# A change to a kernel

A Trainium2 kernel in raw Bass. Each change is traced through the code before it is run; then its result is given, and at the end why.

## The inputs

From the reference program:

~~~python
D_MODEL = 1024
BATCH = 1
SEQ = 512
DEPTH = 1
GRID_W = 64
CTX_LEN = 256
N_MIXERS = 2
RMS_EPS = 1e-6
HG_HEADS = 8
HG_KDIM = D_MODEL // HG_HEADS
HG_VDIM = D_MODEL // HG_HEADS
HG_CHUNK = 64
N_HG = (DEPTH + N_MIXERS - 1) // N_MIXERS
S5_GROUP = 16
S5_GROUPS = D_MODEL // S5_GROUP
S5_STATE = 64
S5_EIG_MAX = -1e-4
S5_DT_MIN = 1e-3
S5_DT_MAX = 1e-1
N_S5 = DEPTH // N_MIXERS
N_EXPERTS = 32
TOP_K = 4
D_FF = D_MODEL
SWIGLU_ALPHA = 1.702
SWIGLU_LIMIT = 7.0
MOE_BLOCK = 128
kernel_name = "hybrid_hgrn2_s5_moe_prefix_dit"
F32 = jnp.float32
_drawn_inputs = setup_inputs
def setup_inputs(seed: int = 0) -> dict:
    key = jax.random.key(seed)
    keys = iter(jax.random.split(key, 40))
    def normal(shape, scale):
        return jax.random.normal(next(keys), shape, F32) * scale
    def gain(shape):
        return 1.0 + normal(shape, 0.02)
    d, g, p, gc = D_MODEL, S5_GROUPS, S5_STATE, S5_GROUP
    n_idx = jnp.arange(p, dtype=F32)
    return {
        "x": normal((BATCH, SEQ, d), 1.0),
        "c": normal((BATCH, d), 1.0),
        "ctx": normal((BATCH, CTX_LEN, d), 1.0),
        "c_ctx": normal((d,), 1.0),
        "mod_w": normal((DEPTH, d, 6 * d), d ** -0.5),
        "mod_b": normal((DEPTH, 6 * d), 0.02),
        "norm1_g": gain((DEPTH, d)),
        "norm2_g": gain((DEPTH, d)),
        "hg_w_in": normal((N_HG, d, 5 * d), d ** -0.5),
        "hg_lb_logits": normal((N_HG + 1, 2, d), 0.1),
        "hg_norm_g": gain((N_HG, d)),
        "hg_w_out": normal((N_HG, d, d), d ** -0.5),
        "s5_a_re": -0.5 + normal((N_S5, 2, g, p), 0.01),
        "s5_a_im": math.pi * n_idx + normal((N_S5, 2, g, p), 0.01),
        "s5_log_dt": jax.random.uniform(next(keys), (N_S5, 2, g), F32, math.log(S5_DT_MIN), math.log(S5_DT_MAX)),
        "s5_b_re": normal((N_S5, g, p, gc), (2 * gc) ** -0.5),
        "s5_b_im": normal((N_S5, g, p, gc), (2 * gc) ** -0.5),
        "s5_c_re": normal((N_S5, 2, g, gc, p), p ** -0.5),
        "s5_c_im": normal((N_S5, 2, g, gc, p), p ** -0.5),
        "s5_d": normal((N_S5, d), 1.0),
        "s5_w_glu": normal((N_S5, d, 2 * d), d ** -0.5),
        "s5_b_glu": normal((N_S5, 2 * d), 0.02),
        "router_w": normal((DEPTH, d, N_EXPERTS), d ** -0.5),
        "router_b": normal((DEPTH, N_EXPERTS), 0.01),
        "moe_w1": normal((DEPTH, N_EXPERTS, d, 2 * D_FF), d ** -0.5),
        "moe_b1": normal((DEPTH, N_EXPERTS, 2 * D_FF), 0.02),
        "moe_w2": normal((DEPTH, N_EXPERTS, D_FF, d), D_FF ** -0.5),
        "moe_b2": normal((DEPTH, N_EXPERTS, d), 0.02),
        "final_g": gain((d,)),
    }
def setup_inputs(seed=0):
    import zlib
    import numpy as np
    out = dict(_drawn_inputs(seed))
    spreads = {}
    factors = {'ctx': 3.467,
     'hg_lb_logits': 5.943,
     'router_b': 2.955,
     'moe_b1': 6.654,
     'moe_b2': 8.0,
     'final_g': 2.726}
    for name, (base, spread) in spreads.items():
        noise = np.random.default_rng([zlib.crc32(name.encode()), seed]).standard_normal(out[name].shape)
        drawn = base * np.exp(spread * noise) if base else spread * noise
        out[name] = jnp.asarray(drawn.astype(out[name].dtype))
    for name, factor in factors.items():
        out[name] = (out[name] * factor).astype(out[name].dtype)
    return out
~~~

## The kernel

This version passes the check below. Parts that the changes do not touch are left out, as marked.

~~~python
import numpy as np
import concourse.bass as bass
from concourse import mybir
from contextlib import ExitStack
F32 = mybir.dt.float32
BF16 = mybir.dt.bfloat16
I32 = mybir.dt.int32
U32 = mybir.dt.uint32
F32R = mybir.dt.float32r
ALU = mybir.AluOpType
ACT = mybir.ActivationFunctionType
AX_X = mybir.AxisListType.X
P = 128
D = 1024
DK = D // P
LAT, CTX = 512, 256
TOK = LAT + CTX
LT, CT, TT = LAT // P, CTX // P, TOK // P
CH = 64
NCH = LAT // CH
E, TOPK = 32, 4
FF = 1024
G = 32
QT = P // G
# ... lines 25 to 33 left out
W1C, W2C = DK, DK // 2
# ... lines 35 to 38 left out
H = DK
class Steps:
    def __init__(self, engine, sem):
        self.engine, self.sem, self.count, self.base = engine, sem, 0, 0
    def mark(self, ins):
        ins.then_inc(self.sem, 1)
        self.count += 1
        return self.count
    def wait(self, count=None):
        self.engine.wait_ge(self.sem, self.base + (self.count if count is None else count))
    def link(self, ins):
        self.mark(ins)
        self.wait()
def build(nc, x, c, ctx_in, c_ctx, mod_w, mod_b, norm1_g, norm2_g, hg_w_in, hg_lb_logits, hg_norm_g,
          hg_w_out, router_w, router_b, moe_w1, moe_b1, moe_w2, moe_b2, final_g, out):
# ... lines 54 to 60 stand in the diff
        place = {}
        def sb(name, shape, dt=F32):
            place[name] = -(-nc.sbuf_base // 32) * 32
            return stack.enter_context(nc.sbuf_tensor(name, shape, dt))
        def sem(name):
            return stack.enter_context(nc.semaphore(name))
        arena = sb("arena", [P, 24576])
        x_sb = sb("x_sb", [P, LT, D])
        aT_t = sb("aT_t", [P, DK * TOK])
        xv_t = sb("xv_t", [P, TT * D])
        ring_t = sb("ring_t", [P, 4096])
        ogT = sb("ogT", [P, DK, LAT])
        rows2 = sb("rows2", [P, 2 * D])
        mwc = arena[:, 0:16384].rearrange("p (k n) -> p k n", k=DK)
        w_sq = arena[:, 16384:24576].rearrange("p (k n) -> p k n", k=DK)
        aT_ctx = rows2[:, :].rearrange("p (k t) -> p k t", k=DK)
        f_sb = aT_t[:, 0:LT * D].rearrange("p (i n) -> p i n", i=LT)
        xv = xv_t[:, :].rearrange("p (i n) -> p i n", i=TT)
        wh = ring_t[:, :].rearrange("p (s k n) -> p s k n", s=4, k=DK)
# ... lines 80 to 89 left out
        qs, sgq, sgg, gs = (take(LAT) for _ in range(4))
        pm = [take(LAT).rearrange("p (a t) -> p a t", a=LT) for _ in range(2)]
        st = [take(NCH * P).rearrange("p (c v) -> p c v", c=NCH) for _ in range(2)]
        koT = [take(TOK).rearrange("p (i k) -> p i k", i=TT) for _ in range(2)]
# ... lines 94 to 111 stand in the diff
        stat = sb("stat", [P, 16])
        rst = sb("rst", [P, 16])
# ... lines 114 to 119 left out
        ones = sb("ones", [P, P])
        tri = sb("tri", [P, P])
        tri16, ones16 = sb("tri16", [P, P], BF16), sb("ones16", [P, P], BF16)
        msk16 = sb("msk16", [P, LT, E], BF16)
        res = sb("res", [P, 2, TOK], BF16)
# ... lines 125 to 131 stand in the diff
        rb_row = sb("rb_row", [P, E])
# ... lines 133 to 136 left out
        lg = rtake(LT * E).rearrange("p (i e) -> p i e", i=LT)
# ... lines 138 to 168 left out
        row_n = [sb(f"row_n{i}", [P, 1], U32) for i in range(2)]
# ... lines 170 to 175 stand in the diff
        tab_nf = rtake(NBT)[0:1]
# ... lines 177 to 186 left out
        seq_c, lim_c, side, off_c = (side_c[:, i:i + 1] for i in range(4))
# ... lines 188 to 194 stand in the diff
        B1_AT, B2_AT = (5, 6, 7, 10, 11, 2, 3, 4), (0, 1, 8, 9)
# ... lines 196 to 202 left out
        wv_hi, wv_lo = at_place("wv_hi", "arena", 0, DK * D), at_place("wv_lo", "arena", DK * D, DK * D)
# ... lines 204 to 212 left out
        g2_row, fin_row = arena[:, 20480:21504], arena[:, 21504:22528]
        sq_out = arena[:, 22528:23552]
        ps = [stack.enter_context(nc.psum_tensor(f"ps{i}", [P, 512], F32)) for i in range(8)]
        def w1_slot(par, pos):
            return w1a[:, (pos + 2) % W1C, :] if par == 0 else big_b[:, B1_AT[pos], :]
        def w2_slot(par, m, a):
            return w2a[:, 2 * m + a, :] if par == 0 else big_b[:, B2_AT[m], a * D:(a + 1) * D]
        names = """lbx_ok lbe_ok dve_gla dve_ew fin_s ld_vec ld_x ld_ctx ld_wout ld_rw ld_rows ld_mb consts pool_s dve_s act_s
        vecs_ps cols_ok c_sig csil_ok mod_ps mod_ok stdev_ok xn_ok xT_ps aT_lat_ok aT_ctx_ok
        v_ps v_ev_a v_ev_d ah_ok al_ok wvh_ok wvl_ok whh_ok whl_ok gm_ok
# ... lines 223 to 244 stand in the diff
        w_in_s = hg_w_in.rearrange("(k p) n -> p k n", p=P)
# ... lines 246 to 248 left out
        def _(sp):
            row = 0
# ... lines 251 to 258 left out
            for k in range(DK):
                sp.dma_start(mwc[:, k, :], mod_w[k * P:(k + 1) * P, 0:2 * D]).then_inc(ld_a1[k], 16)
            sp.wait_ge(S["stdev_ok"], 1)
            for k in range(4):
                sp.dma_start(w_sq[:, 2 * k:2 * k + 2, :],
                             hg_w_in[2 * k * P:2 * (k + 1) * P, D:2 * D].rearrange("(a p) n -> p a n", p=P)
                             ).then_inc(ld_a2[k], 16)
# ... lines 266 to 309 stand in the diff
            def load_w2(par, e, k):
                to = w2a[:, 2 * k:2 * k + 2, :] if par == 0 else \
# ... lines 312 to 330 stand in the diff
            for pos in range(3, 5):
                load_w1(1, 1, pos)
# ... lines 333 to 339 left out
            with sp.Fori(0, n_pairs) as i:
                for par in range(2):
# ... lines 342 to 357 left out
                    with sp.If(new_next):
                        for k in range(W2C):
                            sp.wait_ge(S["w2_used"], i * (2 * W2C) + (par * W2C + k + 1))
                            load_w2(1 - par, e_next, k)
                    with sp.Else():
                        for k in range(W2C):
                            sp.wait_ge(S["w2_used"], i * (2 * W2C) + (par * W2C + k + 1))
                            sp.sem_inc(ld_w2[1 - par][k], 16)
# ... lines 366 to 372 stand in the diff
            for i in range(LT):
                sp.dma_start(ygat[:, i], yrows.rearrange("(k i p) n -> i p k n", k=TOPK, p=P)[i]
                             ).then_inc(gath[i], 16)
            for i in range(LT):
                sp.wait_ge(S["fin_ok"], i + 1)
                sp.dma_start(out[i * P:(i + 1) * P, :], hx[:, i, :]).then_inc(S["out_st"], 16)
            sp.wait_ge(S["out_st"], 16 * LT)
        @block.gpsimd
        def _(pool):
            me = Steps(pool, S["pool_s"])
# ... lines 383 to 404 left out
            me.wait()
            pool.tensor_copy(mk[:, :, :, :], mkf).then_inc(S["consts"], 1)
            for side_n, order in enumerate(STREAM):
                for n, rank in enumerate(order):
# ... lines 409 to 415 stand in the diff
                      channel_multiplier=0, allow_small_or_imprecise_dtypes=True).then_inc(S["consts"], 1)
            pool.iota(slot_io[:, :].rearrange("p (q t) -> p q t", q=QT), pattern=[[0, QT], [1, G]], base=0,
                      channel_multiplier=0, allow_small_or_imprecise_dtypes=True).then_inc(S["consts"], 1)
            pool.iota(thr, pattern=[[G, LAT // G]], base=0, channel_multiplier=0,
                      allow_small_or_imprecise_dtypes=True).then_inc(S["consts"], 1)
# ... lines 421 to 484 left out
        def _(act):
            me = Steps(act, S["act_s"])
# ... lines 487 to 492 left out
            for n, i in enumerate((*range(CT, TT), *range(CT))):
                if i == 0:
                    act.wait_ge(S["ld_ctx"], 16)
                src = xv[:, i, :] if i < CT else x_sb[:, i - CT, :]
# ... lines 497 to 513 left out
            def split_hi(h, s):
                act.wait_ge(ld_wh[s], 16 * h + 16)
                if not (isinstance(h, int) and h == 0):
                    act.wait_ge(sec_done[s], h)
                A(wh_hi[s][:, :].rearrange("p (k n) -> p k n", k=DK), wh[:, s], ACT.Copy).then_inc(S["whh_ok"], 1)
            act.wait_ge(S["wvl_ok"], DK)
            for s in range(4):
# ... lines 521 to 527 stand in the diff
                me.base, me.count = base + per_head * h, 0
                act.wait_ge(S["zc_ps"], h + 1)
                if prev is not None:
# ... lines 531 to 595 left out
            act.sem_inc(S["rs_ok"], 1)
# ... lines 597 to 599 left out
            head(H - 1, 1, False)
            evac_koT(H)
            read_o(H)
# ... lines 603 to 614 stand in the diff
                if i:
                    me.wait()
                me.mark(A(aT_t[:, 5120:6144], x_sb[:, i, :], ACT.Square, accum_out=stat[:, 8 + i:9 + i]))
                me.wait()
                A(rst[:, 8 + i:9 + i], stat[:, 8 + i:9 + i], ACT.Sqrt, bias=eps_t[:, :],
                  scale=1.0 / D).then_inc(S["stdev2_ok"], 1)
# ... lines 621 to 665 left out
        def _(dve):
            V = nc.vector
            me = Steps(dve, S["dve_s"])
# ... lines 669 to 684 left out
            dve.sem_inc(S["lbx_ok"], 1)
            dve.wait_ge(S["stdev_ok"], 1)
            me.link(V.reciprocal(rst[:, 0:TT], rst[:, 0:TT]))
            for i in range(TT):
                src = xv[:, i, :] if i < CT else x_sb[:, i - CT, :]
# ... lines 690 to 716 left out
            for k in range(DK):
                V.tensor_tensor(aTc_lo[k][:, :], aT_ctx[:, k, :], aTc_hi[:, k * CTX:(k + 1) * CTX].bitcast(F32),
                                ALU.subtract).then_inc(S["al_ok"], 1)
            def split_lo(h, s):
                dve.wait_ge(S["whh_ok"], 4 * h + (s + 1))
                V.tensor_tensor(wh_lo[s][:, :].rearrange("p (k n) -> p k n", k=DK), wh[:, s],
                                wh_hi[s][:, :].bitcast(F32).rearrange("p (k n) -> p k n", k=DK),
                                ALU.subtract).then_inc(S["whl_ok"], 1)
            for s in range(4):
# ... lines 726 to 732 stand in the diff
            me.link(V.tensor_tensor(hd[:, 0:2], hd[:, 2:4], hd[:, 6:8], ALU.mult))
            me.mark(V.tensor_scalar(hd[:, 2:4], hd[:, 0:2], -1.0, 1.0, ALU.mult, ALU.add))
            me.mark(V.tensor_scalar(hd[:, 4:6], hd[:, 0:2], 1.0, None, ALU.subtract))
# ... lines 736 to 738 left out
            dve.wait_ge(S["consts"], 5)
# ... lines 740 to 744 left out
            me.mark(V.tensor_scalar(side16[:, 0:1], side, -1.0, 1.0, ALU.mult, ALU.add))
# ... lines 746 to 755 stand in the diff
                for d in range(2):
# ... lines 757 to 760 left out
            def states(h1):
                gla.base, gla.count = 17 * (h1 - 1), 0
                dve.wait_ge(S["b_ps"], h1)
                for d in range(2):
                    first = 0 if d == 0 else NCH - 1
# ... lines 766 to 782 left out
                V.tensor_tensor(ogT[:, ho, :], osb, gs, ALU.mult).then_inc(S["og_ok"], 1)
            def decays(h, d):
# ... lines 785 to 800 left out
                V.tensor_scalar(ko[d][:, 0:CTX], bc[d][:, 0:CTX], -1.0, bc[d][:, il:il + 1],
                                ALU.mult, ALU.add).then_inc(S["bo_ok"], 1)
            def head(h, prev, split):
                ew.base, ew.count = 6 * h, 0
                V.tensor_copy(hc[:, :], hcols[:, bass.ds(h, 1), :].squeeze(1)).then_inc(S["hc_ok"], 1)
                if split:
                    split_lo(h + 1, 0)
                if prev is not None:
# ... lines 809 to 814 stand in the diff
                    states(h)
                dve.wait_ge(S["g_sig"], h + 1)
                V.tensor_tensor(sgg, ps[0][:, :], sgg, ALU.mult).then_inc(S["gm_ok"], 1)
# ... lines 818 to 830 left out
                V.tensor_copy(gs, sgg).then_inc(S["gs_ok"], 1)
                for d in range(2):
                    dve.wait_ge(S["exp_ok"], 2 * h + (d + 1))
                    ew.wait()
                    V.tensor_tensor(qe[d], qe[d], qs, ALU.mult)
                    V.tensor_tensor(ke[d], ke[d], sgk[d][:, CTX:TOK], ALU.mult)
                    V.tensor_tensor(lfq[d][:, CTX:TOK], lfq[d][:, CTX:TOK], qs, ALU.mult)
# ... lines 838 to 843 stand in the diff
                head(h, h - 1, True)
            head(H - 1, H - 2, False)
            consume_scores(H)
            states(H)
            gate(H, H - 1)
# ... lines 849 to 909 stand in the diff
            me.wait()
            for i in range(LT):
                me.mark(V.max_index(i8[:, i, :], v8[:, i, :], lg[:, i, :]))
            me.wait()
            me.mark(V.tensor_copy(i8f, i8))
            V.tensor_tensor(ew4, v8[:, :, 0:TOPK], v8[:, :, 0:1].broadcast_to([P, LT, TOPK]),
                            ALU.subtract).then_inc(S["e_v_ok"], 1)
# ... lines 917 to 1016 left out
            dve.sem_inc(S["ring_free"], 1)
# ... lines 1018 to 1035 left out
            me = Steps(dve, S["fin_s"])
# ... lines 1037 to 1050 left out
                V.tensor_tensor(hx[:, i, :], hx[:, i, :], y0, ALU.add).then_inc(S["fin_sq"], 1)
# ... lines 1052 to 1055 left out
        def _(pe):
            mm, tr = nc.tensor.matmul, nc.tensor.transpose
# ... lines 1058 to 1083 left out
            def two_parts(bank, th, tl, mh, ml, start, stop):
                mm(bank, th, mh, start=start, stop=False)
                mm(bank, th, ml, start=False, stop=False)
                return mm(bank, tl, mh, start=False, stop=stop)
            def v_half(n, k):
                i = v_tile[n // 2]
                wc = slice(k * D + (n % 2) * 512, k * D + (n % 2) * 512 + 512)
                if i < CT:
                    th = aTc_hi[:, k * CTX + i * P:k * CTX + (i + 1) * P]
                    tl = aTc_lo[k][:, i * P:(i + 1) * P]
# ... lines 1094 to 1102 stand in the diff
                    transpose_xn(k + 1)
                pe.wait_ge(S["al_ok"], k + 1)
                pe.wait_ge(S["wvl_ok"], k + 1)
                for n in range(4):
# ... lines 1107 to 1119 stand in the diff
                pe.wait_ge(S["whl_ok"], 4 * h + (s + 1))
                for k in range(DK):
                    kc, tc = slice(k * P, (k + 1) * P), slice(k * LAT, (k + 1) * LAT)
# ... lines 1123 to 1125 left out
            def scores(h1):
                pe.wait_ge(S["ew_ok"], h1)
                pe.wait_ge(S["rs_ok"], 2 * h1 - 1)
                for d in range(2):
                    for ch in range(NCH):
                        r = slice((ch % 2) * CH, (ch % 2) * CH + CH)
                        cs = slice(ch * CH, (ch + 1) * CH)
                        col = d * 256 + (ch // 2) * CH
                        mm(ps[4][r, col:col + CH], ke[d][:, cs], qe[d][:, cs], start=True, stop=True)
                for d in range(2):
                    for n in range(LT):
                        tr(ps[5 if d == 0 else 7][:, n * P:(n + 1) * P], ko[d][:, CTX + n * P:CTX + (n + 1) * P],
                           ident[:, :])
                    for n in range(CT):
                        last = tr(ps[6][:, (d * CT + n) * P:(d * CT + n + 1) * P], ko[d][:, n * P:(n + 1) * P],
                                  ident[:, :])
                last.then_inc(S["a_ps"], 1)
            def outer(h1, zc_seen):
                pe.wait_ge(S["koT_ok"], h1)
                pe.wait_ge(S["pm_ok"], h1)
                pe.wait_ge(S["zc_sig"], zc_seen)
                for d in range(2):
                    for i in range(CT):
                        mm(ps[4][:, d * P:(d + 1) * P], koT[d][:, i, :], v_h[:, i, :], start=(i == 0),
                           stop=(i == CT - 1))
                    for ch in range(NCH):
                        if ch == (NCH - 1 if d == 0 else 0):
                            continue
                        r = slice((ch % 2) * CH, (ch % 2) * CH + CH)
                        bank = ps[(5, 6)[ch % 2] if d == 0 else (7, 2)[ch % 2]]
                        last = mm(bank[:, (ch // 2) * P:(ch // 2 + 1) * P], koT[d][r, CT + ch // 2, :],
                                  v_h[r, CT + ch // 2, :], start=True, stop=True)
                last.then_inc(S["b_ps"], 1)
            def outputs(h1):
                pe.wait_ge(S["st_ok"], h1)
                for d in range(2):
                    for n in range(LT):
                        mm(ps[5][:, n * P:(n + 1) * P], v_h[:, CT + n, :], pm[d][:, n, :],
                           start=(d == 0 and n == 0), stop=False, skip_group_check=True)
                for d in range(2):
                    for ch in range(NCH):
                        last = mm(ps[5][:, ch * CH:(ch + 1) * CH], st[d][:, ch, :],
                                  lfq[d][:, CTX + ch * CH:CTX + (ch + 1) * CH], start=False,
                                  stop=(d == 1 and ch == NCH - 1), skip_group_check=True)
                last.then_inc(S["o_ps"], 1)
            def sum_squares(h1):
                pe.wait_ge(S["sq_ok"], h1)
                mm(ps[6][:, :], ones[:, :], sq, start=True, stop=True).then_inc(S["ss_ps"], 1)
            def head(h, prev, pending=False):
                if prev is not None:
                    pe.wait_ge(S["zc_sig"], h)
                for s in range(2):
                    pe.wait_ge(S["whl_ok"], 4 * h + (s + 1))
                    for k in range(DK):
                        kc = slice(k * P, (k + 1) * P)
                        last = two_parts(ps[2][:, s * CTX:(s + 1) * CTX], wh_hi[s][:, kc], wh_lo[s][:, kc],
# ... lines 1182 to 1187 stand in the diff
                section(h, 0, ps[0], S["zf_ps"])
                if prev is not None:
                    pe.wait_ge(S["zb_sig"], h)
# ... lines 1191 to 1202 left out
            pe.wait_ge(S["al_ok"], 2 * DK)
            head(0, None)
            head(1, 1)
# ... lines 1206 to 1276 stand in the diff
            last.then_inc(S["tab_ps"], 1)
# ... lines 1278 to 1311 left out
            pe.sem_inc(S["w2_used"], W2C)
# ... lines 1313 to 1374 left out
~~~

## The check

Each version is built for the chip and then run in the instruction-level simulator with its race detector on. The run must end, and the outputs must be finite and agree with the reference within bounds. A version can fail by a data race, a semaphore race, a deadlock, NaN or inf, wrong values, a read of memory that it has not written, or a refusal by the build. The simulator fills memory that was never written with NaN and refuses most reads of bytes that still belong to an earlier tile.

## Change 1, to the kernel above

~~~diff
--- before.py
+++ after.py
@@ -54,7 +54,7 @@
     frows = nc.dram_tensor("frows", [LAT, D], F32, kind="Internal").ap()
     yrows = nc.dram_tensor("yrows", [TOPK * LAT, D], F32, kind="Internal").ap()
     hrows = nc.dram_tensor("hrows", [LAT, D], F32, kind="Internal").ap()
-    g2d = nc.dram_tensor("g2d", [1, D], F32, kind="Internal").ap()
+    mrows = nc.dram_tensor("mrows", [4, D], F32, kind="Internal").ap()
     fquarters = frows.rearrange("r (q n) -> (r q) n", q=QT)
     yquarters = yrows.rearrange("r (q n) -> (r q) n", q=QT)
     with ExitStack() as stack:
@@ -94,18 +94,16 @@
         v_h = take(TOK).rearrange("p (i v) -> p i v", i=TT)
         assert at[0] <= 16384
         osb, sq = rows2[:, 0:LAT], rows2[:, LAT:2 * LAT]
-        g1_row, sh2_row, G2_row = (arena[:, i * D:(i + 1) * D] for i in range(3))
-        modq = arena[:, 4 * D:5 * D]
-        mbq, n2q = xv_t[:, 4 * D:5 * D], xv_t[:, 5 * D:6 * D]
+        g1_row, sh2_row, G2_row = (arena[:, 20480 + i * D:20480 + (i + 1) * D] for i in range(3))
+        modq = rows2[:, D:2 * D]
+        mod_s = [ogT[:, 4 * n:4 * n + 4, :] for n in range(2)]
+        mbq, n2q = ogT[:, 0:2, :].rearrange("p a t -> p (a t)"), ogT[:, 2:4, :].rearrange("p a t -> p (a t)")
         x_flat = x_sb[:, :, :].rearrange("p i n -> p (i n)")
-        mw_slot = [0, 1, 2, 3, 0, 1, 3, 0]
-        mw_buf = [ring_t[:, :], aT_t[:, 0:4 * D], x_flat, xv_t[:, 0:4 * D]]
-        mw_of = [mw_buf[s] for s in mw_slot]
-        mw_nth = [mw_slot[:k + 1].count(mw_slot[k]) for k in range(DK)]
+        wo = [ring_t[:, :].rearrange("p (k n) -> p k n", k=DK),
+              arena[:, 16384:20480].rearrange("p (k n) -> p k n", k=DK)]
         cols = sb("cols", [P, 112])
         csil = sb("csil", [P, DK, 2])
         QD = 32
-        csb = rows2[:, D:D + DK * QD].rearrange("p (k m) -> p k m", k=DK)
         sc16 = sb("sc16", [P, 16])
         modc = sb("modc", [P, 16, 2])
         G1 = sb("G1", [P, DK, 2])
@@ -125,7 +123,6 @@
         mk = sb("mk", [P, 2, LT, CH], mybir.dt.uint8)
         mkf = xv_t[:, 2048:2048 + 512].rearrange("p (d a t) -> p d a t", d=2, a=LT)
         rw = sb("rw", [P, DK, E])
-        ed_t = ogT[0:E, 0, 0:E]
         c32 = rw[:, :, :]
         modt = x_flat[:, 7 * LAT:8 * LAT]
         junk2 = arena[:, 16384:16384 + D]
@@ -170,6 +167,7 @@
         row_s = [sb(f"row_s{i}", [P, 1], U32) for i in range(2)]
         wk = sb("wk", [P, LT, TOPK])
         bef = sb("bef", [P, NBT])
+        ed_t = bef[0:E, 0:E]
         tab_e = sb("tab_e", [1, NBT], I32)
         tab_l, tab_new = (nc.alloc_sbuf_tensor_at(n, [1, NBT], I32, offset=place["res"] + 4 * NW + 4 * i * NBT)
                           for i, n in enumerate(("tab_l", "tab_new")))
@@ -188,7 +186,7 @@
         pmod = sb("pmod", [P, 1])
         sel = [sb(f"sel{i}", [96, G], BF16) for i in range(2)]
         bias3 = sb("bias3", [96, 3 * FF], BF16)
-        b_raw = arena[0:96, 8 * D:8 * D + 3 * FF]
+        b_raw = xv_t[0:96, 0:3 * FF]
         w1a = arena[:, 0:16384].rearrange("p (k n) -> p k n", k=DK)
         w2a = arena[:, 16384:24576].rearrange("p (k n) -> p k n", k=DK)
         big_b = nc.alloc_sbuf_tensor_at("big_b", [P, 12, 2 * FF], F32, offset=place["x_sb"])
@@ -223,22 +221,25 @@
         zc_ps zf_ps zb_ps q_ps g_ps a_ps b_ps o_ps ss_ps
         zc_sig zf_sig zb_sig q_sig g_sig qs_ok gs_ok koT_ok pm_ok st_ok o_ev sq_ok rs_ok og_ok
         hc_ok lnf_ok b_ok bm_ok bo_ok exp_ok ew_ok
-        csb_ok mod_used modq_ok bias_ok rows_ps rows_a rows_d yo_ps h_ok stdev2_ok f_ok fT_ps fT_a fT_d lg_ps
+        mod_used modr_ok modq_ok bias_ok yo_ps h_ok stdev2_ok f_ok fT_ps fT_a fT_d lg_ps
         e_v_ok e_w_ok msk_ok tab_ps row_ok tab_ok
         frow_st pt_ok xi_ps idx_ok rows_ok go xt_ps xta_ok xtb_ok z_ps sig_ok act_ok at_ps at_ok y_ok
-        w1_used w2_used sel_ok ld_br ring_free h_st g2_st y0_ok arena_free fin_sq fin_std fin_ok out_st""".split()
+        w1_used w2_used sel_ok ld_br ring_free h_st mrow_st ld_mrow y0_ok arena_free fin_sq fin_std fin_ok out_st""".split()
         S = {n: sem(n) for n in names}
         ld_a1 = [sem(f"ld_a1_{k}") for k in range(DK)]
         ld_a2 = [sem(f"ld_a2_{k}") for k in range(4)]
         ld_wh = [sem(f"ld_wh{s}") for s in range(4)]
         sec_done = [S["zf_ps"], S["zb_ps"], S["q_ps"], S["g_ps"]]
-        ld_mod = [sem(f"ld_mod{s}") for s in range(4)]
+        ld_mod = [sem(f"ld_mod{s}") for s in range(2)]
         gath = [sem(f"gath{i}") for i in range(LT)]
         ld_w1 = [ld_a1, [sem(f"ld_b1_{k}") for k in range(DK)]]
         ld_w2 = [ld_a2, [sem(f"ld_b2_{k}") for k in range(4)]]
         ld_xg = [sem(f"ld_xg{i}") for i in range(2)]
         y_st = [sem(f"y_st{i}") for i in range(2)]
         v_tile = (*range(CT, TT), *range(CT))
+        V_BANK = (0, 1, 2, 3, 4, 5, 0, 1, 2, 3, 4, 5)
+        V_AFTER = (0, 0, 0, 0, 0, 0, 0, 1, 2, 3, 4, 5)
+        YO_BANK = (1, 3, 0, 2, 4, 7, 5, 6)
         block = stack.enter_context(nc.Block())
         vecs = ring_t[0:112, 0:P]
         SEC = [2, 3, 0, 4]
@@ -266,44 +267,48 @@
             sp.wait_ge(S["vecs_ps"], 1)
             for s in range(4):
                 sp.dma_start(wh[:, s], w_in_s[:, :, SEC[s] * D:SEC[s] * D + P]).then_inc(ld_wh[s], 16)
-            with sp.Fori(1, H) as h:
-                for s in range(4):
-                    sp.wait_ge(S["whl_ok"], h * 4 + (s - 3))
-                    sp.dma_start(wh[:, s], w_in_s[:, :, bass.ds((h - 1) * P + (SEC[s] * D + P), P)]).then_inc(ld_wh[s], 16)
-            def load_mod(k):
-                sp.dma_start(mw_of[k], mod_w[k * P:(k + 1) * P, 2 * D:6 * D]).then_inc(ld_mod[mw_slot[k]], 16)
-            sp.wait_ge(S["whl_ok"], 4 * H)
-            sp.dma_start(rw[:, :, :], router_w.rearrange("(k p) e -> p k e", p=P)).then_inc(S["ld_rw"], 16)
-            sp.dma_start(rb_row[:, :], router_b.partition_broadcast(P)).then_inc(S["ld_rw"], 16)
-            load_mod(0)
+            def load_mod(m):
+                k, n = m // 2, m % 2
+                src = mod_w[k * P:(k + 1) * P, 2 * D:6 * D].rearrange("p (q n t) -> p q n t", q=QT, n=2)
+                sp.dma_start(mod_s[n], src[:, :, n, :]).then_inc(ld_mod[n], 16)
+            sp.wait_ge(S["al_ok"], DK)
+            for m in range(14):
+                if m >= 2:
+                    sp.wait_ge(S["mod_used"], m - 1)
+                load_mod(m)
             for s in range(4):
-                sp.wait_ge(sec_done[s], H)
-            load_mod(1)
-            load_mod(2)
-            for kw in range(DK):
-                sp.dma_start(w_sq[:, kw, :], hg_w_out[kw * P:(kw + 1) * P, :]).then_inc(S["ld_wout"], 16)
-            sp.wait_ge(S["gs_ok"], H)
-            load_mod(3)
+                sp.wait_ge(S["whl_ok"], s + 1)
+                sp.dma_start(wh[:, s], w_in_s[:, :, SEC[s] * D + P:SEC[s] * D + 2 * P]).then_inc(ld_wh[s], 16)
+            for m in range(14, 16):
+                sp.wait_ge(S["mod_used"], m - 1)
+                load_mod(m)
+            sp.wait_ge(S["mod_used"], 16)
             for q in range(4):
                 sp.dma_start(mbq[q * QD:(q + 1) * QD, :], mod_b[(2 + q) * D:(3 + q) * D].partition_broadcast(QD)
                              ).then_inc(S["ld_mb"], 16)
             sp.dma_start(n2q[2 * QD:3 * QD, :], norm2_g.partition_broadcast(QD)).then_inc(S["ld_mb"], 16)
-            sp.wait_ge(S["mod_used"], 1)
-            load_mod(4)
-            sp.wait_ge(S["mod_used"], 2)
-            load_mod(5)
-            sp.wait_ge(S["mod_used"], 4)
-            load_mod(6)
+            with sp.Fori(2, H) as h:
+                for s in range(4):
+                    sp.wait_ge(S["whl_ok"], h * 4 + (s - 3))
+                    sp.dma_start(wh[:, s], w_in_s[:, :, bass.ds((h - 1) * P + (SEC[s] * D + P), P)]).then_inc(ld_wh[s], 16)
+            sp.wait_ge(S["whl_ok"], 4 * H)
+            sp.dma_start(rw[:, :, :], router_w.rearrange("(k p) e -> p k e", p=P)).then_inc(S["ld_rw"], 16)
+            sp.dma_start(rb_row[:, :], router_b.partition_broadcast(P)).then_inc(S["ld_rw"], 16)
+            w_out_s = hg_w_out.rearrange("(k p) n -> p k n", p=P)
+            sp.dma_start(wo[0], w_out_s[:, :, 0:512]).then_inc(S["ld_wout"], 16)
+            sp.wait_ge(S["modq_ok"], 1)
+            sp.dma_start(mrows, modq[0:P:QD, :]).then_inc(S["mrow_st"], 16)
+            for s in range(4):
+                sp.wait_ge(sec_done[s], H)
             sp.dma_start(x_sb[:, :, :], x.rearrange("(i p) n -> p i n", p=P)).then_inc(S["ld_x"], 16)
-            sp.wait_ge(S["mod_used"], 5)
-            load_mod(7)
-            sp.wait_ge(S["o_ps"], H)
-            sp.wait_ge(S["og_ok"], H)
+            sp.wait_ge(S["mrow_st"], 16)
+            for row, to in enumerate((g1_row, sh2_row, G2_row)):
+                sp.dma_start(to, mrows[row].partition_broadcast(P)).then_inc(S["ld_mrow"], 16)
+            sp.dma_start(wo[1], w_out_s[:, :, 512:1024]).then_inc(S["ld_wout"], 16)
+            sp.wait_ge(S["gs_ok"], H)
             for part in range(3):
                 sp.dma_start(b_raw[part * E:(part + 1) * E, 0:2 * FF], moe_b1).then_inc(S["ld_br"], 16)
                 sp.dma_start(b_raw[part * E:(part + 1) * E, 2 * FF:3 * FF], moe_b2).then_inc(S["ld_br"], 16)
-            sp.wait_ge(S["modq_ok"], 1)
-            sp.dma_start(g2d, modq[3 * QD:3 * QD + 1, :]).then_inc(S["g2_st"], 16)
             def load_w1(par, e, pos):
                 sp.dma_start(w1_slot(par, pos), moe_w1[bass.ds(e * D + K_OF[pos] * P, P), :]
                              ).then_inc(ld_w1[par][pos], 16)
@@ -312,19 +317,18 @@
                     big_b[:, B2_AT[k], :].rearrange("p (a n) -> p a n", a=2)
                 sp.dma_start(to, moe_w2[bass.ds(e * FF + 2 * k * P, 2 * P), :].rearrange("(a p) n -> p a n", p=P)
                              ).then_inc(ld_w2[par][k], 16)
-            sp.wait_ge(S["bias_ok"], 1)
-            sp.wait_ge(S["g2_st"], 16)
-            for pos in range(W1C - 2):
+            sp.wait_ge(S["o_ps"], H)
+            sp.wait_ge(S["og_ok"], H)
+            for pos in range(W1C):
                 load_w1(0, 0, pos)
             for i in range(LT):
                 sp.wait_ge(S["f_ok"], i + 1)
                 sp.dma_start(frows[i * P:(i + 1) * P, :], f_sb[:, i, :]).then_inc(S["frow_st"], 16)
                 sp.dma_start(hrows[i * P:(i + 1) * P, :], x_sb[:, i, :]).then_inc(S["h_st"], 16)
             sp.wait_ge(S["arena_free"], 1)
-            for pos in range(W1C - 2, W1C):
-                load_w1(0, 0, pos)
             for k in range(W2C):
                 load_w2(0, 0, k)
+            sp.wait_ge(S["bias_ok"], 1)
             for pos in range(3):
                 load_w1(1, 1, pos)
             sp.wait_ge(S["lg_ps"], LT)
@@ -366,7 +370,7 @@
                     over_w1(AHEAD, W1C)
             for i in range(LT):
                 sp.dma_start(hx[:, i, :], hrows[i * P:(i + 1) * P, :]).then_inc(S["ld_rows"], 16)
-            sp.dma_start(g2_row, g2d[0].partition_broadcast(P)).then_inc(S["ld_rows"], 16)
+            sp.dma_start(g2_row, mrows[3].partition_broadcast(P)).then_inc(S["ld_rows"], 16)
             sp.dma_start(fin_row, final_g.partition_broadcast(P)).then_inc(S["ld_rows"], 16)
             for par in range(2):
                 sp.wait_ge(y_st[par], n_pairs * 16 + 16)
@@ -409,7 +413,16 @@
                     me.mark(pool.memset(seq[:, rank:rank + 1], float(side_n * 2 * E + n)))
             me.wait()
             pool.tensor_copy(ident16[:, :], ident[0:E, 0:E]).then_inc(S["consts"], 1)
-            pool.wait_ge(S["yo_ps"], 1)
+            pool.wait_ge(S["ld_br"], 16 * 6)
+            me.link(pool.tensor_scalar(b_raw[:, FF:2 * FF], b_raw[:, FF:2 * FF], 1.0, None, ALU.add))
+            me.link(pool.tensor_copy(bias3[:, :], b_raw))
+            for part in range(1, 3):
+                r = slice(part * E, (part + 1) * E)
+                for _ in range(part):
+                    me.link(pool.tensor_tensor(b_raw[r], b_raw[r], bias3[r, :], ALU.subtract))
+                    me.link(pool.tensor_copy(bias3[r, :], b_raw[r]))
+            pool.sem_inc(S["bias_ok"], 1)
+            pool.wait_ge(S["yo_ps"], 5)
             pool.iota(io_e, pattern=[[1, E]], base=0, channel_multiplier=0,
                       allow_small_or_imprecise_dtypes=True).then_inc(S["consts"], 1)
             pool.iota(io_c.rearrange("p (b s) -> p b s", s=2), pattern=[[1, NBT // 2], [4 * E, 2]], base=0,
@@ -521,7 +534,7 @@
                 split_hi(0, s)
             for n in range(0, 2 * TT, 2):
                 act.wait_ge(S["v_ps"], n + 1)
-                A(xv[:, v_tile[n // 2], 0:512], ps[n % 8][:, :], ACT.Copy).then_inc(S["v_ev_a"], 1)
+                A(xv[:, v_tile[n // 2], 0:512], ps[V_BANK[n]][:, :], ACT.Copy).then_inc(S["v_ev_a"], 1)
             base = me.count
             per_head = 8
             def head(h, prev, split):
@@ -603,12 +616,9 @@
             rms(H)
             me.base, me.count = base + per_head * H, 0
             act.wait_ge(S["og_ok"], H)
-            for q in range(3):
-                act.wait_ge(S["rows_ps"], q + 1)
-                A((g1_row, sh2_row, G2_row)[q][:, 0:512], ps[4 + q][:, :], ACT.Copy).then_inc(S["rows_a"], 1)
             def fT_copy(i):
                 act.wait_ge(S["fT_ps"], i + 1)
-                A(ogT[:, 0:4, i * P:(i + 1) * P], ps[4][:, :].rearrange("p (k t) -> p k t", k=4),
+                A(ogT[:, 0:4, i * P:(i + 1) * P], ps[1][:, :].rearrange("p (k t) -> p k t", k=4),
                   ACT.Copy).then_inc(S["fT_a"], 1)
             for i in range(LT):
                 act.wait_ge(S["h_ok"], i + 1)
@@ -726,7 +736,7 @@
                 split_lo(0, s)
             for n in range(1, 2 * TT, 2):
                 dve.wait_ge(S["v_ps"], n + 1)
-                V.tensor_copy(xv[:, v_tile[n // 2], 512:1024], ps[n % 8][:, :]).then_inc(S["v_ev_d"], 1)
+                V.tensor_copy(xv[:, v_tile[n // 2], 512:1024], ps[V_BANK[n]][:, :]).then_inc(S["v_ev_d"], 1)
             dve.wait_ge(S["lbe_ok"], 1)
             me.link(V.tensor_tensor(hd[:, 6:8], hd[:, 2:4], hd[:, 4:6], ALU.add))
             me.link(V.reciprocal(hd[:, 6:8], hd[:, 6:8]))
@@ -746,10 +756,20 @@
             me.link(V.tensor_scalar(lim_c, side, float(2 * E), float(2 * E), ALU.mult, ALU.add))
             me.link(V.tensor_scalar(ed_t, seq[:, :], lim_c, None, ALU.is_lt))
             me.link(V.scalar_tensor_tensor(ahead16[:, :], seq[:, :], seq_c, ed_t, ALU.is_gt, ALU.mult))
-            V.tensor_copy(csb, csil[:, :, 0:1].broadcast_to([P, DK, QD])).then_inc(S["csb_ok"], 1)
             me.wait()
             gla = Steps(dve, S["dve_gla"])
             ew = Steps(dve, S["dve_ew"])
+            def mod_rows_out():
+                dve.wait_ge(S["mod_used"], 2 * DK)
+                for n in range(2):
+                    me.mark(V.tensor_copy(modq[:, n * 512:n * 512 + 512], ps[6 + n][:, :]))
+            def mod_rows_add():
+                dve.wait_ge(S["ld_mb"], 16 * 5)
+                me.wait()
+                me.link(V.tensor_tensor(modq, modq, mbq, ALU.add))
+                r = slice(2 * QD, 3 * QD)
+                V.scalar_tensor_tensor(modq[r], modq[r], 1.0, n2q[r], ALU.add, ALU.mult).then_inc(S["modq_ok"], 1)
+                dve.wait_ge(S["modq_ok"], 1)
             def consume_scores(h1):
                 dve.wait_ge(S["a_ps"], h1)
                 V.memset(stat[:, 15:16], 0.0)
@@ -809,6 +829,8 @@
                     consume_scores(h)
                 if split:
                     split_lo(h + 1, 1)
+                if prev is None:
+                    mod_rows_out()
                 dve.wait_ge(S["q_sig"], h + 1)
                 V.tensor_tensor(qs, ps[3][:, :], sgq, ALU.mult).then_inc(S["qs_ok"], 1)
                 if prev is not None:
@@ -838,6 +860,8 @@
                     ew.mark(V.tensor_tensor(ko[d], ko[d], sgk[d], ALU.mult))
                 ew.wait()
                 dve.sem_inc(S["ew_ok"], 1)
+                if prev is None:
+                    mod_rows_add()
                 assert ew.count == 6
             head(0, None, True)
             with dve.Fori(1, H - 1) as h:
@@ -849,61 +873,45 @@
             dve.wait_ge(S["o_ps"], H)
             V.tensor_copy(tri16[:, :], tri[:, :])
             V.tensor_copy(ones16[:, :], ones[:, :])
-            dve.wait_ge(S["mod_used"], DK)
-            dve.wait_ge(S["ld_mb"], 16 * 5)
-            for n in range(2):
+            dve.wait_ge(S["ld_mrow"], 16 * 3)
+            dve.wait_ge(S["ld_x"], 32)
+            def attn_out(j):
+                i, n = j % LT, j // LT
+                dve.wait_ge(S["yo_ps"], j + 1)
                 c0 = slice(n * 512, n * 512 + 512)
-                me.mark(V.tensor_tensor(modq[:, c0], ps[n][:, :], mbq[:, c0], ALU.add))
-            me.wait()
-            r = slice(2 * QD, 3 * QD)
-            me.link(V.scalar_tensor_tensor(modq[r], modq[r], 1.0, n2q[r], ALU.add, ALU.mult))
-            dve.sem_inc(S["modq_ok"], 1)
-            for q in range(3):
-                dve.wait_ge(S["rows_ps"], 3 + q + 1)
-                V.tensor_copy((g1_row, sh2_row, G2_row)[q][:, 512:1024], ps[q][:, :]).then_inc(S["rows_d"], 1)
-            dve.wait_ge(S["ld_br"], 16 * 6)
-            me.link(V.tensor_scalar(b_raw[:, FF:2 * FF], b_raw[:, FF:2 * FF], 1.0, None, ALU.add))
-            me.link(V.tensor_copy(bias3[:, :], b_raw))
-            for part in range(1, 3):
-                r = slice(part * E, (part + 1) * E)
-                for _ in range(part):
-                    me.link(V.tensor_tensor(b_raw[r], b_raw[r], bias3[r, :], ALU.subtract))
-                    me.link(V.tensor_copy(bias3[r, :], b_raw[r]))
-            dve.sem_inc(S["bias_ok"], 1)
-            dve.wait_ge(S["rows_a"], 3)
-            dve.wait_ge(S["rows_d"], 3)
-            def fT_copy(i):
-                dve.wait_ge(S["fT_ps"], i + 1)
-                V.tensor_copy(ogT[:, 4:8, i * P:(i + 1) * P],
-                              ps[5][:, :].rearrange("p (k t) -> p k t", k=4)).then_inc(S["fT_d"], 1)
-            dve.wait_ge(S["ld_x"], 32)
-            for i in range(LT):
-                for n in range(2):
-                    j = 2 * i + n
-                    dve.wait_ge(S["yo_ps"], j + 1)
-                    c0 = slice(n * 512, n * 512 + 512)
-                    tmp = xv_t[:, 1024 + j * 512:1536 + j * 512]
-                    me.link(V.tensor_tensor(tmp, ps[j % 4][:, :], g1_row[:, c0], ALU.mult))
-                    ins = V.tensor_tensor(x_sb[:, i, c0], x_sb[:, i, c0], tmp, ALU.add)
-                    if n:
-                        ins.then_inc(S["h_ok"], 1)
-                    else:
-                        me.mark(ins)
-                if i:
-                    fT_copy(i - 1)
+                tmp = xv_t[:, 3 * D + (j % 4) * 512:3 * D + (j % 4) * 512 + 512]
+                me.link(V.tensor_tensor(tmp, ps[YO_BANK[j]][:, :], g1_row[:, c0], ALU.mult))
+                ins = V.tensor_tensor(x_sb[:, i, c0], x_sb[:, i, c0], tmp, ALU.add)
+                if n:
+                    ins.then_inc(S["h_ok"], 1)
+                else:
+                    me.mark(ins)
+            def f_tile(i):
                 dve.wait_ge(S["h_ok"], i + 1)
                 dve.wait_ge(S["stdev2_ok"], i + 1)
                 me.link(V.reciprocal(rst[:, 8 + i:9 + i], rst[:, 8 + i:9 + i]))
                 me.link(V.scalar_tensor_tensor(f_sb[:, i, :], x_sb[:, i, :], rst[:, 8 + i:9 + i], G2_row,
                                                ALU.mult, ALU.mult))
                 V.tensor_tensor(f_sb[:, i, :], f_sb[:, i, :], sh2_row, ALU.add).then_inc(S["f_ok"], 1)
+            def fT_copy(i):
+                dve.wait_ge(S["fT_ps"], i + 1)
+                V.tensor_copy(ogT[:, 4:8, i * P:(i + 1) * P],
+                              ps[4][:, :].rearrange("p (k t) -> p k t", k=4)).then_inc(S["fT_d"], 1)
+            for j in range(LT + 1):
+                attn_out(j)
+            for i in range(LT):
+                if i + 1 < LT:
+                    attn_out(LT + i + 1)
+                f_tile(i)
+                if i:
+                    fT_copy(i - 1)
             dve.wait_ge(S["f_ok"], LT)
             dve.sem_inc(S["arena_free"], 1)
             fT_copy(LT - 1)
             dve.wait_ge(S["lg_ps"], LT)
             dve.wait_ge(S["ld_rw"], 32)
             dve.wait_ge(S["consts"], N_CONST)
-            me.link(V.tensor_tensor(lg, ps[6][:, 0:LT * E].rearrange("p (i e) -> p i e", i=LT),
+            me.link(V.tensor_tensor(lg, ps[3][:, 0:LT * E].rearrange("p (i e) -> p i e", i=LT),
                                     rb_row[:, :].unsqueeze(1).broadcast_to([P, LT, E]), ALU.add))
             for i in range(LT):
                 me.mark(V.max(v8[:, i, :], lg[:, i, :]))
@@ -1094,9 +1102,21 @@
                 else:
                     tc = slice(k * LAT + (i - CT) * P, k * LAT + (i - CT + 1) * P)
                     th, tl = aT_hi[:, tc], aT_lo[:, tc]
-                last = two_parts(ps[n % 8][:, :], th, tl, wv_hi[:, wc], wv_lo[:, wc], k == 0, k == DK - 1)
+                last = two_parts(ps[V_BANK[n]][:, :], th, tl, wv_hi[:, wc], wv_lo[:, wc], k == 0, k == DK - 1)
                 if k == DK - 1:
                     last.then_inc(S["v_ps"], 1)
+            def mod_rows(m):
+                k, n = m // 2, m % 2
+                pe.wait_ge(ld_mod[n], 16 * (k + 1))
+                for q in range(QT):
+                    last = mm(ps[6 + n][q * QD:(q + 1) * QD, :], c32[:, k, :], mod_s[n][:, q, :],
+                              start=(k == 0), stop=(k == DK - 1))
+                last.then_inc(S["mod_used"], 1)
+            def v_with_rows(n):
+                for k in range(DK):
+                    v_half(n, k)
+                    if n >= 5 and k % 4 == 3:
+                        mod_rows(2 * (n - 5) + k // 4)
             pe.wait_ge(S["mod_ok"], 2)
             for k in range(DK):
                 if k >= 1 and k + 1 < DK:
@@ -1107,13 +1127,13 @@
                     v_half(n, k)
             pe.wait_ge(S["aT_ctx_ok"], DK)
             for n in range(4, 8):
-                for k in range(DK):
-                    v_half(n, k)
+                if n >= 6:
+                    pe.wait_ge(S["v_ev_a" if n % 2 == 0 else "v_ev_d"], V_AFTER[n] // 2 + 1)
+                v_with_rows(n)
             pe.wait_ge(S["al_ok"], 2 * DK)
             for n in range(8, 12):
-                pe.wait_ge(S["v_ev_a" if n % 2 == 0 else "v_ev_d"], (n - 8) // 2 + 1)
-                for k in range(DK):
-                    v_half(n, k)
+                pe.wait_ge(S["v_ev_a" if n % 2 == 0 else "v_ev_d"], V_AFTER[n] // 2 + 1)
+                v_with_rows(n)
             pe.wait_ge(S["v_ev_a"], TT)
             pe.wait_ge(S["v_ev_d"], TT)
             def section(h, s, bank, done):
@@ -1182,6 +1202,8 @@
                                          aTc_hi[:, k * CTX:(k + 1) * CTX], aTc_lo[k][:, :], k == 0, k == DK - 1)
                     if s == 0 and pending:
                         sum_squares(h - 1)
+                    if prev is None:
+                        mod_rows(14 + s)
                 last.then_inc(S["zc_ps"], 1)
                 if prev is not None:
                     pe.wait_ge(S["gm_ok"], h)
@@ -1206,71 +1228,66 @@
             with pe.Fori(2, H) as h:
                 head(h, 1, True)
             sum_squares(H - 1)
-            def mod_rows(k):
-                pe.wait_ge(ld_mod[mw_slot[k]], 16 * mw_nth[k])
-                for n in range(2):
-                    for q in range(4):
-                        r = slice(q * QD, (q + 1) * QD)
-                        last = mm(ps[n][r, :], csb[:, k, :], mw_of[k][:, q * D + n * 512:q * D + n * 512 + 512],
-                                  start=(k == 0), stop=(k == DK - 1))
-                last.then_inc(S["mod_used"], 1)
-            pe.wait_ge(S["csb_ok"], 1)
-            pe.wait_ge(S["gm_ok"], H)
-            pe.wait_ge(S["zb_sig"], H)
-            for k in range(3):
-                mod_rows(k)
-            scores(H)
-            mod_rows(3)
-            outer(H, H)
-            mod_rows(4)
-            outputs(H)
-            sum_squares(H)
-            for k in range(5, DK):
-                mod_rows(k)
-            pe.wait_ge(S["rs_ok"], 2 * H)
-            pe.wait_ge(S["modq_ok"], 1)
-            for n in range(2):
-                for q in range(3):
-                    mm(ps[4 + q if n == 0 else q][:, :], ones[q * QD:q * QD + 1, :],
-                       modq[q * QD:q * QD + 1, n * 512:n * 512 + 512], start=True, stop=True).then_inc(S["rows_ps"], 1)
+            def out_part(j, first, last_k):
+                i, n = j % LT, j // LT
+                for k in range(first, last_k):
+                    last = mm(ps[YO_BANK[j]][:, :], ogT[:, k, i * P:(i + 1) * P], wo[n][:, k, :],
+                              start=(k == 0), stop=(k == DK - 1))
+                if last_k == DK:
+                    last.then_inc(S["yo_ps"], 1)
             def f_transposed(i):
                 pe.wait_ge(S["f_ok"], i + 1)
-                pe.wait_ge(S["rows_a"], 3)
                 if i:
                     pe.wait_ge(S["fT_a"], i)
                     pe.wait_ge(S["fT_d"], i)
                 for k in range(DK):
-                    last = tr(ps[4 + k // 4][:, (k % 4) * P:(k % 4 + 1) * P], f_sb[:, i, k * P:(k + 1) * P],
+                    last = tr(ps[1 if k < 4 else 4][:, (k % 4) * P:(k % 4 + 1) * P], f_sb[:, i, k * P:(k + 1) * P],
                               ident[:, :])
                 last.then_inc(S["fT_ps"], 1)
             def logits(i):
                 pe.wait_ge(S["fT_a"], i + 1)
                 pe.wait_ge(S["fT_d"], i + 1)
-                pe.wait_ge(S["ld_rw"], 32)
                 for k in range(DK):
-                    last = mm(ps[6][:, i * E:(i + 1) * E], ogT[:, k, i * P:(i + 1) * P], rw[:, k, :],
+                    last = mm(ps[3][:, i * E:(i + 1) * E], ogT[:, k, i * P:(i + 1) * P], rw[:, k, :],
                               start=(k == 0), stop=(k == DK - 1))
                 last.then_inc(S["lg_ps"], 1)
+            pe.wait_ge(S["ld_wout"], 16)
+            pe.wait_ge(S["og_ok"], H - 2)
+            pe.wait_ge(S["zb_sig"], H)
+            out_part(0, 0, H - 2)
+            pe.wait_ge(S["qs_ok"], H)
+            out_part(1, 0, H - 2)
+            pe.wait_ge(S["gm_ok"], H)
+            out_part(2, 0, H - 2)
+            scores(H)
+            pe.wait_ge(S["og_ok"], H - 1)
+            for j in range(3):
+                out_part(j, H - 2, H - 1)
+            outer(H, H)
+            outputs(H)
+            out_part(3, 0, H - 1)
+            sum_squares(H)
+            pe.wait_ge(S["ld_wout"], 32)
+            for j in range(4, 6):
+                out_part(j, 0, H - 1)
             pe.wait_ge(S["og_ok"], H)
-            pe.wait_ge(S["ld_wout"], 16 * DK)
-            for i in range(LT):
-                for n in range(2):
-                    j = 2 * i + n
-                    if j < 3:
-                        pe.wait_ge(S["rows_d"], j + 1)
-                    elif j >= 4:
-                        pe.wait_ge(S["h_ok"], i - 1)
-                    for k in range(DK):
-                        last = mm(ps[j % 4][:, :], ogT[:, k, i * P:(i + 1) * P], w_sq[:, k, n * 512:(n + 1) * 512],
-                                  start=(k == 0), stop=(k == DK - 1))
-                    last.then_inc(S["yo_ps"], 1)
-                if i >= 2:
-                    logits(i - 2)
-                if i >= 1:
-                    f_transposed(i - 1)
-            logits(LT - 2)
-            f_transposed(LT - 1)
-            logits(LT - 1)
+            for j in range(6):
+                out_part(j, H - 1, H)
+            pe.wait_ge(S["o_ev"], H)
+            pe.wait_ge(S["sq_ok"], H)
+            out_part(6, 0, H)
+            pe.wait_ge(S["rs_ok"], 2 * H + 1)
+            out_part(7, 0, H)
+            pe.wait_ge(S["ld_rw"], 32)
+            f_transposed(0)
+            f_transposed(1)
+            pe.wait_ge(S["h_ok"], 2)
+            logits(0)
+            f_transposed(2)
+            logits(1)
+            f_transposed(3)
+            logits(2)
+            logits(3)
             pe.wait_ge(S["msk_ok"], 1)
             for i in range(LT):
                 last = mm(ps[1][0:E, 0:2], msk16[:, i, :], ones16[:, 0:2], start=(i == 0), stop=(i == LT - 1))
~~~

### Trace

1. The hunks in order.
- DRAM `g2d` becomes `mrows` [4, D].
- `g1_row`, `sh2_row`, `G2_row` move to arena 20480..23552, `modq` to rows2 1024..2048, `mod_s`, `mbq`, `n2q` into ogT. `wo[0]` is ring_t and `wo[1]` is arena 16384..20480. `csb` goes.
- `ed_t` moves to `bef`, `b_raw` to xv_t 0..3072.
- Semaphores: `ld_mod` drops to 2; `mrow_st` and `ld_mrow` are new. `V_BANK`, `V_AFTER`, `YO_BANK` are new.
- SP reorders all loads, with `ld_wout` now raised by two DMAs.
- Pool takes the bias split; its iotas wait for `yo_ps` 5.
- ACT evacuates through `V_BANK` and loses the row copies; fT uses bank 1.
- DVE gets `mod_rows_out`, `mod_rows_add`, `attn_out`, `f_tile`; fT uses bank 4 and logits bank 3.
- PE interleaves `mod_rows` with the v projection, and output parts with the last head.

2. Does a v bank get overwritten before evacuation? n=6 writes bank 0 after `v_ev_a` >= 1 (n=0). n=7 writes bank 1 after `v_ev_d` >= 1 (n=1). n=8 waits a >= 2, n=9 d >= 2, n=10 a >= 3 (n=4, bank 4), n=11 d >= 3 (n=5, bank 5). Every reuse is covered.

3. Are all 16 mod pieces multiplied once? `mod_rows(2 * (n - 5) + k // 4)` gives 0,1 at n=5 and 12,13 at n=11; head 0 adds 14 and 15. Bank 6+n accumulates k=0..7, with `start` at k=0 in each 32-partition quadrant. The Trainium skill's PSUM page makes the zero region one bank times the quadrants written, so the four q groups do not clear one another. Each piece is [128, 4, 512], which fits ogT's 4 slices. Piece m is loaded after `mod_used` >= m-1, so piece m-2 has been read; `ld_mod[n]` >= 16(k+1) sees one load in flight. The writer of c32 is in omitted lines; no line printed contradicts column 0 holding c.

4. Can SP and PE block each other here? Pieces 0..13 need `mod_used` at most 12, reached in n=11. The wh loads of head 1 need `whl_ok` 1..4, raised before the heads. Pieces 14 and 15 need 13 and 14, both raised before head 0. PE then runs 14 and 15, SP sees 16 and loads mbq and n2q. DVE waits `mod_used` 16 in head 0, after `split_lo(1, 1)`, and PE needs nothing later from DVE to reach it. No cycle.

5. Is modq sound? DVE copies banks 6 and 7 before `ew_ok` 1, and `scores(1)`, which next writes those banks, waits for it. `mod_rows_add` waits all five `ld_mb` DMAs and the copies. ogT is overwritten by DVE's own gate only in the following head, after the adds. Row q*32 of modq goes to mrows[q]: g1, sh2, (1+sc2)*n2, g2. The old csb already used the start of the rows2 half; the remainder shows no other printed user.

6. Does moving the bias split to Pool lose an order? Pool waits 96 on `ld_br`, with six DMAs in all, and links each step, so consecutive Pool instructions are separated by waits. Operands are SBUF only and on equal partitions. b_raw is loaded after `gs_ok` H, the gate that the old load into xv_t had. bias3 reaches PE through Pool's later `consts` increments, DVE's wait on `N_CONST`, and `msk_ok`. Slots 5..7 of big_b start at float 10240, which is xv_t; SP waits `bias_ok` and `arena_free` before filling them. Pool's iotas wait `yo_ps` 5, so parts 0..3, the readers of ring_t, are over.

7. Are output banks free? Banks 1, 3, 0 wait `zb_sig` H, `qs_ok` H, `gm_ok` H. Banks 2, 4, 7 follow `outputs(H)`, hence `st_ok` H. Bank 5 waits `o_ev` H and `sq_ok` H, and bank 6 `rs_ok` 2H+1; `scores` waiting 2*h1-1 fits one initial increment and two per head, so 2H+1 is reachable. fT(0) writes banks 1 and 4 after `f_ok` 1, which follows DVE reading j=0 and j=4. Logits in bank 3 wait `h_ok` 2, after j=1 and j=5. These close.

8. Is the data of `wo[0]` known to be present? SP issues
`sp.dma_start(wo[0], w_out_s[:, :, 0:512]).then_inc(S["ld_wout"], 16)`
and later
`sp.dma_start(wo[1], w_out_s[:, :, 512:1024]).then_inc(S["ld_wout"], 16)`.
Between them SP waits `modq_ok` 1, `mrow_st` 16 and `sec_done[s]` H. `modq_ok` was raised in head 0; `mrow_st` belongs to another DMA; the four section signals come from PE's last head. None waits on `ld_wout`.

9. Could PE's consumption hold the second DMA back instead? `pe.wait_ge(S["ld_wout"], 16)` comes after `head(H-1)` and `sum_squares(H - 1)`, that is, after `sec_done` has reached H. SP may therefore issue `wo[1]` before PE passes its wait at 16. Both DMAs may be in flight on one semaphore, which then climbs toward 32 by single engine increments.

10. Does one queue make this safe? The Trainium skill's DMA page says that completion is not FIFO per issuing engine, and that two DMAs in flight sharing one semaphore let a wait at 16 pass through the later one's early increments. Nine from the first and seven from the second make 16 while parts of ring_t are still landing; `out_part(0, 0, H - 2)` reads them. The removed code waited `16 * DK`, the full total, so its shared semaphore was harmless. The later wait at 32 is a total and is sound; the wait at 16 is not.

11. Other shared semaphores: `ld_mb` 80, `ld_br` 96, `ld_mrow` 48, `ld_rw` 32 are totals. The `ld_x` 32 load follows the first one's use. Only `ld_wout` is waited at an intermediate value.

12. The weights would usually land in time, giving right numbers, but the wait at 16 can be met by different increments. The forecast is a semaphore race report on `ld_wout`; the remaining doubt is whether the detector treats one issuing queue as ordered.

Verdict before the run: it fails with a semaphore race (chance of passing: 21 in 100).

### Result

The version failed with a semaphore race.

~~~text
SemaphoreRace: PE (I-3613) waits for semaphore $108 ld_wout >= 16, which can be met by SP (I-197) (incremented it to 16) and also by SP (I-209) (incremented it to 32): on hardware the wait may pass after either.
~~~

## Trying a fix

Steps 8 to 10 found it. PE's wait `ld_wout` >= 16 can be met by SP's I-197, the `wo[0]` load, or by I-209, the `wo[1]` load. The second must follow the first's full 16; one SP wait supplies that without another semaphore.

~~~diff
--- before.py
+++ after.py
@@ -305,4 +305,5 @@
             for row, to in enumerate((g1_row, sh2_row, G2_row)):
                 sp.dma_start(to, mrows[row].partition_broadcast(P)).then_inc(S["ld_mrow"], 16)
+            sp.wait_ge(S["ld_wout"], 16)
             sp.dma_start(wo[1], w_out_s[:, :, 512:1024]).then_inc(S["ld_wout"], 16)
             sp.wait_ge(S["gs_ok"], H)
~~~

SP now issues `wo[1]` only once all 16 increments of `wo[0]` have arrived, so its own increments are ordered after those PE's first wait counts, and the wait at 32 stays a total. The `wo[0]` DMA needs nothing more from SP, so no deadlock arises. Counts and space do not change. The remaining risk is a fault the report hid, in the moved buffers or in the left-out lines that use them. Chance of passing: 80 in 100.

The patched version passed the check.

The run confirms that the wait cures the fault; the patched version was not run on a chip. "The second must follow the first's full 16" is too narrow: increments of `wo[1]` ordered after PE's wait would also be safe. The patch gives up the overlap of the two weight loads, and it holds back the `b_raw` loads queued behind `wo[1]`.

## Why change 1 failed

The deciding rule is in the message, and the Trainium skill's DMA page states it for the hardware: two DMAs in flight on one semaphore can satisfy a wait before the first has fully landed. The kernel before the change waited for the total, `16 * DK`, which protected its shared semaphore. By that page a chip could read stale parts of `wo[0]` and give wrong numbers; not run.

The trace in hindsight. The forecast was right. Steps 8 to 10 decided it.
- Step 1, "SP reorders all loads", is false: the `mwc` loads and the `load_w1` and `load_w2` calls inside `sp.Fori(0, n_pairs)`, for example, stay as they were.
- Step 4, "reached in n=11", is false: `mod_rows(2 * (n - 5) + k // 4)` runs pieces 10 and 11 at n=10, so `mod_used` reaches 12 there. The step's finding of no cycle does not change.
- Step 5, "the remainder shows no other printed user", is false: `aT_ctx = rows2[:, :]` covers all 2048 floats. DVE reads it in the `al_ok` subtractions, and PE waits `al_ok` 2*DK before pieces 14 and 15, which `mod_rows_out` waits for.
- Step 11, "Only `ld_wout` is waited at an intermediate value", is false: `ld_mod[n]` is waited at `16 * (k + 1)`, 16 to 128. The `mod_used` gate keeps one load in flight there, as step 3 said.

The c32 contents in step 3 and the `rs_ok` count in step 7 rested on left-out lines. The result settles step 12's doubt: one issuing queue is not treated as ordering the increments of these two DMAs on `ld_wout`.

To carry over. When a load is split into DMAs that share a semaphore and a consumer now waits at less than their total, check that the later DMA cannot be issued until the earlier has landed or that wait has passed; the same issuing engine does not order them.
